# A change to a kernel

A Trainium2 kernel in Tile for eight cores. Each change is traced through the code before it is run; then its result is given, and at the end why.

## The inputs

From the reference program:

~~~python
D_MODEL = 1024
BATCH = 1
SEQ = 512
DEPTH = 4
N_MIXERS = 4
EPS = 1e-6
D_FF = 2816
FFN_CONV = 3
D_RNN = 1280
LRU_BLOCKS = 10
LRU_BLK = D_RNN // LRU_BLOCKS
LRU_CONV = 4
LRU_C = 8.0
D_INNER = 2 * D_MODEL
SSD_HEAD_DIM = 64
SSD_HEADS = D_INNER // SSD_HEAD_DIM
SSD_GROUPS = 4
SSD_HPG = SSD_HEADS // SSD_GROUPS
SSD_STATE = 128
SSD_CONV = 4
SSD_CHUNK = 128
SSD_GN = SSD_GROUPS * SSD_STATE
SSD_CONV_DIM = D_INNER + 2 * SSD_GN
SSD_IN = D_INNER + SSD_CONV_DIM + SSD_HEADS
SWA_HEAD_DIM = 64
SWA_Q_HEADS = D_MODEL // SWA_HEAD_DIM
SWA_KV_HEADS = 4
SWA_GQA = SWA_Q_HEADS // SWA_KV_HEADS
SWA_IN = (SWA_Q_HEADS + 2 * SWA_KV_HEADS) * SWA_HEAD_DIM
WINDOW = 128
SWA_BLOCK = 128
ROPE_THETA = 500000.0
ROT_DIM = SWA_HEAD_DIM // 4
HGRN_EXPAND = 128
HGRN_HEADS = D_MODEL // HGRN_EXPAND
HGRN_DK = HGRN_EXPAND
HGRN_DV = D_MODEL // HGRN_HEADS
HGRN_FD = HGRN_HEADS * HGRN_DK
HGRN_IN = 2 * HGRN_FD + 2 * D_MODEL
HGRN_CHUNK = 64
N_LRU = (DEPTH + 3) // 4
~~~

The reference program's inputs, by name, type and shape, before any split over the cores:

~~~text
x: bfloat16 [1, 512, 1024]
mix_norm: bfloat16 [4, 1024]
ffn_norm: bfloat16 [4, 1024]
ffn_w_up: bfloat16 [4, 1024, 5632]
ffn_conv_w: bfloat16 [4, 3, 5632]
ffn_conv_b: bfloat16 [4, 5632]
ffn_w_down: bfloat16 [4, 2816, 1024]
lru_w_in: bfloat16 [1, 1024, 2560]
lru_conv_w: bfloat16 [1, 4, 1280]
lru_conv_b: bfloat16 [1, 1280]
lru_w_gate: bfloat16 [1, 10, 128, 256]
lru_b_gate: bfloat16 [1, 10, 256]
lru_lambda: bfloat16 [1, 1280]
lru_w_out: bfloat16 [1, 1280, 1024]
ssd_w_in: bfloat16 [1, 1024, 5152]
ssd_conv_w: bfloat16 [1, 4, 3072]
ssd_conv_b: bfloat16 [1, 3072]
ssd_dt_bias: bfloat16 [1, 32]
ssd_a_log: bfloat16 [1, 32]
ssd_d: bfloat16 [1, 32]
ssd_norm: bfloat16 [1, 2048]
ssd_w_out: bfloat16 [1, 2048, 1024]
swa_w_in: bfloat16 [1, 1024, 1536]
swa_q_norm: bfloat16 [1, 64]
swa_k_norm: bfloat16 [1, 64]
swa_sinks: bfloat16 [1, 16]
swa_w_out: bfloat16 [1, 1024, 1024]
hgrn_w_in: bfloat16 [1, 1024, 4096]
hgrn_norm: bfloat16 [1, 128]
hgrn_w_out: bfloat16 [1, 1024, 1024]
hgrn_lower_bounds: bfloat16 [4, 1024]
~~~

## The kernel

This version passes the check below. Parts that the changes do not touch are left out, as marked.

~~~python
import math
import ml_dtypes
import numpy as np
import concourse.bass as bass
from concourse import mybir
ALL = ("core_a", "core_b", "hbm")
F32 = mybir.dt.float32
BF = mybir.dt.bfloat16
H16 = mybir.dt.float16
ACT = mybir.ActivationFunctionType
ALU = mybir.AluOpType
AX = mybir.AxisListType
EPS = 1e-6
HALO = 4
MANUAL = {mybir.EngineType.PE}
A2A, AG = 3.2, 2.9
LAG = 2
def input_shard_spec():
    return {
        "ffn_w_down": (None, ALL, None),
        "ssd_w_out": (None, ALL, None),
        "swa_w_out": (None, ALL, None),
        "hgrn_w_out": (None, ALL, None),
    }
def _tables():
# ... lines 26 to 46 left out
    fl["scanone"] = np.tile((np.arange(256) % 64 != 0).astype(np.float64)[None, :], (128, 1))
# ... lines 48 to 61 left out
def kernel(tc, ins, outs):
    nc = tc.nc
    tables = [(nc.inline_tensor(a, name=f"tab{i}_np"), a.shape[1], off) for i, (a, off) in enumerate(_tables())]
    NS = 2
    import contextlib
    es = contextlib.ExitStack()
    with es:
        def pool(name, bufs, **kw):
            return es.enter_context(tc.tile_pool(name=name, bufs=bufs, **kw))
        const = pool("const", 1)
        wpool = pool("w", 1)
        work = pool("work", 2)
        small = pool("small", 3)
        psA = pool("psA", 4, space=bass.MemoryType.PSUM)
        psB = pool("psB", 2, space=bass.MemoryType.PSUM)
        psC = pool("psC", 2, space=bass.MemoryType.PSUM)
        pid = nc.sync.partition_id()
# ... lines 79 to 83 left out
        warm = const.tile([128, 1], F32, name="warm")
        nc.vector.memset(warm[:], 1.0)
        nc.scalar.activation(warm[:], warm[:], ACT.Ln)
        tabs = [const.tile([128, n], F32 if i in (0, 3) else BF, name=f"tab{i}") for i, (_, n, _) in enumerate(tables)]
        for i in (1, 0):
            nc.scalar.dma_start(out=tabs[i][:], in_=tables[i][0][:, :])
        xres = [const.tile([128, 256], F32, name=f"xres{h}") for h in range(NS)]
        xin = const.tile([32, NS, 1024], BF, name="xin")
# ... lines 92 to 94 left out
        PN = const.tile([64, 128], BF, name="PN")
        nc.scalar.dma_start(out=PN[0:32, :], in_=ins["mix_norm"].rearrange("l (b p) -> (l b) p", p=128))
        nc.scalar.dma_start(out=PN[32:64, :], in_=ins["ffn_norm"].rearrange("l (b p) -> (l b) p", p=128))
        PL = const.tile([16, 128], BF, name="PL")
# ... lines 99 to 107 left out
        def wtile(name, shape, tag=None, bufs=1):
            return wpool.tile(shape, BF, name=name, tag=tag or name, bufs=bufs)
        def kview(ap):
            return ap.rearrange("(b p) c -> p b c", p=128)
# ... lines 112 to 124 left out
        PF = const.tile([16, 704], BF, name="PF")
# ... lines 126 to 131 left out
        PS = const.tile([27, 128], BF, name="PS")
# ... lines 133 to 146 left out
        brow = const.tile([128, 160], BF, name="brow")
# ... lines 148 to 151 left out
        nc.sync.dma_start(out=brow[:, 12:14], in_=ins["swa_sinks"][0, bass.ds(pid * 2, 2)].partition_broadcast(128))
        nc.sync.dma_start(out=brow[:, 16:80], in_=ins["swa_q_norm"][0, :].partition_broadcast(128))
        nc.sync.dma_start(out=brow[:, 80:144], in_=ins["swa_k_norm"][0, :].partition_broadcast(128))
        selrow = const.tile([128, 8], F32, name="selrow")
        selt = nc.inline_tensor(
            np.ascontiguousarray(
                (np.arange(8)[:, None] // 2 == np.arange(8)[None, :] // 2).astype(np.float32) / 512.0
            ),
            name="seltab",
        )
        nc.sync.dma_start(out=selrow[:], in_=selt[bass.ds(pid, 1), :].rearrange("o c -> (o c)").partition_broadcast(128))
        for i in (2, 3):
            nc.sync.dma_start(out=tabs[i][:], in_=tables[i][0][:, :])
        w_up, w_dn = [None] * 4, [None] * 4
        W = {}
# ... lines 167 to 169 left out
            def a():
                w_up[l] = wtile(f"w_up{l}", [128, 8, 704], "w_up", 2)
                w_dn[l] = wtile(f"w_dn{l}", [128, 3, 1024], "w_dn", 2)
                return [
                    (w_up[l][:, :, 0:352], wu[:, :, bass.ds(pid * 352, 352)]),
                    (w_dn[l][0:96, 2, :], wd[256:352, :]),
                ]
            def b():
                return [
                    (w_up[l][:, :, 352:704], wu[:, :, bass.ds(pid * 352 + 2816, 352)]),
                    (w_dn[l][:, 0:2, :], wd[0:256, :].rearrange("(b p) c -> p b c", p=128)),
                ]
# ... lines 182 to 185 left out
        def ssd_a():
            W["ssdc"] = t = wtile("w_ssdc", [128, 8, 512], "w_in", 2)
            return [
                (t[:, :, 0:256], sw[:, :, bass.ds(pid * 256 + 2048, 256)]),
                (t[:, :, 256:384], sw[:, :, bass.ds(g2 * 128 + 4096, 128)]),
                (t[:, :, 384:512], sw[:, :, bass.ds(g2 * 128 + 4608, 128)]),
            ]
        def ssd_b():
            W["ssdz"] = t = wtile("w_ssdz", [128, 8, 260], "w_z")
            W["ssdo"] = o = wtile("w_ssdo", [128, 2, 1024], "w_o", 2)
            return [
                (t[:, :, 0:256], sw[:, :, bass.ds(pid * 256, 256)]),
                (t[:, :, 256:260], sw[:, :, bass.ds(pid * 4 + 5120, 4)]),
                (o[:], ins["ssd_w_out"][0].rearrange("(b p) c -> p b c", p=128)),
            ]
        def swa_a():
            W["swa"] = t = wtile("w_swa", [128, 8, 256], "w_z")
            return [
                (t[:, :, 0:128], aw[:, :, bass.ds(pid * 128, 128)]),
                (t[:, :, 128:192], aw[:, :, bass.ds(g2 * 64 + 1024, 64)]),
            ]
        def swa_b():
            W["swao"] = o = wtile("w_swao", [128, 1, 1024], "w_o", 2)
            return [
                (W["swa"][:, :, 192:256], aw[:, :, bass.ds(g2 * 64 + 1280, 64)]),
                (o[:, 0, :], ins["swa_w_out"][0]),
            ]
        def hgrn_p(j):
            return (W["hg"][:, :, 128 * j : 128 * j + 128], hw[:, :, bass.ds(pid * 128 + 1024 * j, 128)])
        def hgrn_a():
            W["hg"] = wtile("w_hg", [128, 8, 512], "w_in", 2)
            return [hgrn_p(2), hgrn_p(3)]
        def hgrn_b():
            W["hgo"] = o = wtile("w_hgo", [128, 1, 1024], "w_o", 2)
            return [hgrn_p(1), hgrn_p(0), (o[:, 0, :], ins["hgrn_w_out"][0])]
        groups = [None, ffn_groups(0), (ssd_a, ssd_b), ffn_groups(1), (swa_a, swa_b), ffn_groups(2), (hgrn_a, hgrn_b), ffn_groups(3)]
        parts = {}
        def order(later, earlier, cls):
            tc.add_manual_dep(
                later.ins, earlier.ins.name, mybir.DependencyInfo(cls, mybir.DependencyReason.DATA), reason="pace"
            )
        def load(s, part, after, sl=None):
            if s > 7:
                return
            if (s, part) not in parts:
                parts[s, part] = groups[s][part]()
            todo = parts[s, part]
            todo = todo if sl is None else todo[0:1] if sl == 0 else todo[1:]
            for dst, src in todo:
                d = nc.sync.dma_start(out=dst, in_=src)
                if after is not None:
                    order(d, after, mybir.DependencyClass.Sync)
        def tb(nm):
            for t, (_, _, off) in zip(tabs, tables):
                if nm in off:
                    return t[:, off[nm][0] : off[nm][0] + off[nm][1]]
        identb, sel = tb("ident"), tb("sel")
        ident = const.tile([128, 128], H16, name="ident")
        nc.vector.tensor_copy(out=ident[:], in_=identb)
        mhalf = const.tile([128, 4], F32, name="mhalf")
        nc.vector.memset(mhalf[:], -0.5)
        ones256 = const.tile([128, 256], BF, name="ones256")
        nc.gpsimd.memset(ones256[:], 1.0)
        for h in range(NS):
            ps = psC.tile([128, 256], F32, name="psx", tag="c")
# ... lines 251 to 256 left out
        def rows_to_cols(P, n, name):
            t = const.tile([128, n], F32, name=name)
            tp = psC.tile([128, n], BF, name="tp", tag="c")
            nc.tensor.transpose(tp[:], P[:], identb[0:n, 0:n])
            nc.vector.tensor_copy(out=t[:], in_=tp[:])
            return t
        prmN = rows_to_cols(PN, 64, "prmN")
        def diags(name, cols, eng):
            t = work.tile([128, len(cols), 128], BF, name=name, tag="dg", bufs=2)
            for i, c in enumerate(cols):
                if eng is nc.vector:
                    nc.vector.tensor_scalar(t[:, i, :], identb, c, None, ALU.mult)
                else:
                    nc.gpsimd.tensor_tensor(out=t[:, i, :], in0=identb, in1=c.to_broadcast([128, 128]), op=ALU.mult)
            return t
        prmF = const.tile([128, 6, 16], F32, name="prmF")
        hc = const.tile([128, 8], F32, name="hc")
        Aneg = const.tile([128, 4], F32, name="Aneg")
        bro = const.tile([128, 160], F32, name="bro")
        qkw = const.tile([128, 3, 64], F32, name="qkw")
        C = {}
        def setup_ffn():
            nc.vector.memset(prmF[:], 0.0)
            tp = psC.tile([128, 6, 16], BF, name="tpF", tag="c")
            for b in range(2):
                for m in range(3):
                    n = 128 if m < 2 else 96
                    c = 352 * b + 128 * m
                    nc.tensor.transpose(tp[:n, 3 * b + m, :], PF[:, c : c + n], identb[0:16, 0:16])
            for b in range(2):
                nc.vector.tensor_copy(out=prmF[:, 3 * b : 3 * b + 2, :], in_=tp[:, 3 * b : 3 * b + 2, :])
                nc.vector.tensor_copy(out=prmF[0:96, 3 * b + 2, :], in_=tp[0:96, 3 * b + 2, :])
        def setup_late():
# ... lines 290 to 297 left out
            hb = const.tile([128, 8], F32, name="hb")
# ... lines 299 to 310 left out
        HT = [const.tile([128, 8, 512], H16, name=f"HT{i}") for i in range(2)]
        AB = [const.tile([128, 2, HALO + 512], H16, name=f"AB{i}") for i in range(6)]
        for t in AB:
            nc.gpsimd.memset(t[:, :, 0:HALO], 0.0)
        NR = 2
        rcv = [const.tile([128, 8, 256], H16, name=f"rcv{i}") for i in range(NR)]
        ssq_all = [const.tile([128, 8, 2], F32, name=f"ssqall{h}") for h in range(2)]
        fin = [HT[0][:, :, 256 * h : 256 * h + 256].bitcast(BF) for h in range(2)]
        shared = [t[:] for t in HT + rcv + ssq_all]
        cc = es.enter_context(
            tc.collective(replica_groups=[list(range(8))], shared_outs=shared, sems=2 * 8 * NS + 4 * NS)
        )
        nsem = [0]
        def sem():
            nsem[0] += 1
            return cc.sems[nsem[0] - 1]
        def norm_send(gcol, h, dst, gate=None, first=False):
            junk = work.tile([128, 256], BF, name="junk")
            ss = small.tile([128, 1], F32, name="ss")
            if first:
                sqx = work.tile([128, 256], F32, name="sqx", tag="acc1")
# ... lines 332 to 336 left out
            st = psC.tile([128, 1], F32, name="st", tag="c")
            nc.tensor.matmul(st[:], lhsT=tb("gsum"), rhs=ss[:], start=True, stop=True)
            ms = small.tile([128, 1], F32, name="ms")
            nc.vector.tensor_scalar(ms[:], st[:], EPS, None, ALU.add)
            rs = small.tile([128, 1], F32, name="rs")
            nc.gpsimd.tensor_tensor(out=rs[:], in0=ms[:], in1=mhalf[:, 0:1], op=ALU.pow)
            hb_ = work.tile([128, 256], H16, name="hbn")
            nc.vector.tensor_scalar(hb_[:], xres[h][:], rs[:], None, ALU.mult)
            yield 0.1, 1.5
            tp = psC.tile([128, 2, 128], H16, name="tpn", tag="c")
            for c in range(2):
                nc.tensor.transpose(tp[:, c, :], hb_[:, 128 * c : 128 * c + 128], ident[:])
            hs = work.tile([128, 8, 32], H16, name="hs")
# ... lines 350 to 358 left out
            inc = cc.remote_dma_broadcast_einops(o, hs[:], remote_sem=s, repeat="R p b f -> S p b (R f)")
            cc.wait_inc(s, inc, acquire=[o])
            if gate is not None:
                gate(last)
        def rr(gens):
            gens = list(gens)
            while gens:
                pe, lat = 0.0, 0.0
                for g in list(gens):
                    try:
                        p_, l_ = next(g)
                        pe, lat = pe + p_, max(lat, l_)
                    except StopIteration:
                        gens.remove(g)
                yield pe, lat
        def out_proj(kt, h):
            part = work.tile([128, 4, 2, 256], H16, name="part")
            for t in range(2):
                for n in range(2):
                    ps = psB.tile([128, 512], F32, name="pso", tag="b")
                    for i, (l, r) in enumerate(kt):
                        nc.tensor.matmul(
                            ps[:], lhsT=l[:, t::2], rhs=r[:, 512 * n : 512 * n + 512],
                            start=i == 0, stop=i == len(kt) - 1,
                        )
                    o = part[:, 2 * n : 2 * n + 2, t, :]
                    i_ = ps[:].rearrange("p (a b) -> p a b", a=2)
                    if n == 0:
                        nc.scalar.copy(out=o, in_=i_)
                    else:
                        nc.vector.tensor_copy(out=o, in_=i_)
                yield 0.3 * len(kt), 0.1
            r = rcv[h]
            s = sem()
            inc = cc.remote_dma_broadcast_einops(
                r[:], part[:].rearrange("p q t f -> p (q t f)"), remote_sem=s,
                rearrange="R (S a) (j f) -> S (j a) R f", sizes=dict(j=8),
            )
            cc.wait_inc(s, inc, acquire=[r[:]])
            return r
        def reduce_in(r, h):
            ps = psC.tile([128, 256], F32, name="psr", tag="c")
            for i in range(8):
                nc.tensor.matmul(ps[:], lhsT=ident[:], rhs=r[:, i, :], start=i == 0, stop=i == 7)
            return nc.vector.tensor_tensor(out=xres[h][:], in0=ps[:], in1=xres[h][:], op=ALU.add)
        def proj(ps, w, c0, m, src, h):
            for b in range(8):
                nc.tensor.matmul(
                    ps, lhsT=w[:, b, c0 : c0 + m], rhs=src[:, b, 256 * h : 256 * h + 256], start=b == 0, stop=b == 7
                )
        def proj_tok(ps, w, c0, n, src, tok):
            for b in range(8):
                nc.tensor.matmul(
                    ps, lhsT=src[:, b, tok : tok + 128], rhs=w[:, b, c0 : c0 + n], start=b == 0, stop=b == 7
                )
        def conv(ps, dg, nt, ab, h, bias=None, m=128):
            o = HALO + 256 * h - (nt - 1)
            for j in range(nt):
                nc.tensor.matmul(
                    ps, lhsT=dg[:m, j, :m], rhs=ab[:m, o + j : o + j + 256], start=j == 0, stop=j == nt - 1 and bias is None
                )
            if bias is not None:
                nc.tensor.matmul(ps, lhsT=bias, rhs=ones256[:], start=False, stop=True)
        def abh(i, h, m=128):
            return AB[i][:m, :, HALO + 256 * h : HALO + 256 * h + 256]
        def ffn_diags(l):
            return diags("dgF", [prmF[:, 3 * b + m, 3 * l + j : 3 * l + j + 1] for m in range(3) for b in range(2) for j in range(3)], nc.gpsimd)
        def ffn(l, h, src, dg):
            y = work.tile([128, 3, 256], H16, name="ffy")
            def up(m):
                n = 128 if m < 2 else 96
                ps = psA.tile([128, 2, 256], F32, name="psu", tag="a")
                for b in range(2):
                    proj(ps[:n, b, :], w_up[l], 352 * b + 128 * m, n, src, h)
                if m == 1:
                    nc.vector.tensor_copy(out=abh(3 + m, h, n), in_=ps[:n])
                else:
                    nc.scalar.copy(out=abh(3 + m, h, n), in_=ps[:n])
            def act(m):
                n = 128 if m < 2 else 96
                pv = psA.tile([128, 2, 256], F32, name="psv", tag="a")
                for b in (1, 0):
                    conv(pv[:n, b, :], dg[:, 6 * m + 3 * b : 6 * m + 3 * b + 3, :], 3, AB[3 + m][:, b, :], h, m=n)
                t = work.tile([128, 256], H16, name="th")
                nc.scalar.activation(t[:n], pv[:n, 1, :], ACT.Silu, bias=prmF[:n, 3 + m, 12 + l : 13 + l])
                nc.vector.scalar_tensor_tensor(
                    out=y[:n, m, :], in0=pv[:n, 0, :], scalar=prmF[:n, m, 12 + l : 13 + l], in1=t[:n],
                    op0=ALU.add, op1=ALU.mult,
                )
            up(0)
            yield 2.0, 0.0
            up(1)
            yield 2.0, 0.0
            act(0)
            yield 0.8, 0.0
            up(2)
            yield 2.0, 0.0
            act(1)
            yield 0.8, 0.0
            act(2)
            yield 0.8, 1.2
            return [(y[: (128 if m < 2 else 96), m, :], w_dn[l][: (128 if m < 2 else 96), m, :]) for m in range(3)]
        lru_state = const.tile([128, 2], F32, name="lst")
        def lru(h, src, dg):
            y = work.tile([128, 2, 256], H16, name="lruy")
            px = psA.tile([128, 2, 256], F32, name="psu", tag="a")
# ... lines 465 to 468 left out
            pgt = psA.tile([128, 2, 256], F32, name="psu", tag="a")
# ... lines 470 to 472 left out
            pv = psA.tile([128, 2, 256], F32, name="psv", tag="a")
            for s in range(2):
                conv(pv[:, s, :], dg[:, 7 * s : 7 * s + 4, :], 4, AB[0][:, s, :], h, bias=dg[:, 7 * s + 4, :])
            xc = work.tile([128, 2, 256], H16, name="xc", tag="h1")
# ... lines 477 to 479 left out
            for s in range(2):
                pg = psA.tile([128, 2, 256], F32, name="psv", tag="a")
# ... lines 482 to 486 left out
                t = work.tile([128, 2, 256], F32, name=f"tr{s}", tag="tr")
                nc.scalar.activation(t[:], pg[:], ACT.Tanh, scale=0.5)
                tr.append(t)
            a = work.tile([128, 2, 256], F32, name="la_", tag="w1")
            m = work.tile([128, 2, 256], F32, name="lm_", tag="w2")
# ... lines 492 to 495 left out
            sq = work.tile([128, 2, 256], F32, name="sq", tag="w3")
# ... lines 497 to 500 left out
            xg = work.tile([128, 2, 256], H16, name="xg", tag="h2")
# ... lines 502 to 505 left out
            ms = work.tile([128, 2, 256], H16, name="lms", tag="h3")
            nc.scalar.activation(ms[:], m[:], ACT.Sqrt, scale=-1.0, bias=1.0)
            w = work.tile([128, 2, 256], H16, name="lw_", tag="h4")
# ... lines 509 to 513 left out
            hs = work.tile([128, 2, 256], H16, name="lhs", tag="h5")
# ... lines 515 to 524 left out
        Sst = const.tile([128, 256], F32, name="Sst")
        nc.gpsimd.memset(Sst[:], 0.0)
        def ssd_diags():
            p = C["prmS"]
            return diags(
                "dgS", [p[:, c : c + 1] for i in range(4) for c in (4 * i, 4 * i + 1, 4 * i + 2, 4 * i + 3, 16 + i)], nc.gpsimd
            )
        def ssd(h, src, dg):
            w_ssdc, w_ssdz, w_ssdo = W["ssdc"], W["ssdz"], W["ssdo"]
            U, negU, Lst, ones, ssdmask = C["U"], C["negU"], C["Lst"], C["ones"], C["ssdmask"]
            xs = work.tile([128, 4, 256], H16, name="ssdx", tag="A")
            def up(q):
                ps = psA.tile([128, 2, 256], F32, name="psu", tag="a")
                for i in range(2):
                    proj(ps[:, i, :], w_ssdc, 256 * q + 128 * i, 128, src, h)
                if q == 0:
                    nc.vector.tensor_copy(out=abh(q, h), in_=ps[:])
                else:
                    nc.scalar.copy(out=abh(q, h), in_=ps[:])
            def cv(q):
                pv = psA.tile([128, 2, 256], F32, name="psv", tag="a")
                for i in range(2):
                    u = 5 * (2 * q + i)
                    conv(pv[:, i, :], dg[:, u : u + 4, :], 4, AB[q][:, i, :], h, bias=dg[:, u + 4, :])
                nc.scalar.activation(xs[:, 2 * q : 2 * q + 2, :], pv[:], ACT.Silu)
# ... lines 550 to 556 left out
            ssq = work.tile([128, 2], F32, name="ssq")
            gy = work.tile([128, 2, 256], F32, name="gy", tag="B")
            def hb4(ap):
                return ap.unsqueeze(2).to_broadcast([128, 4, 64])
            def gates(c):
                pz = psA.tile([128, 512], F32, name="psu", tag="a")
                proj_tok(pz[:, 0:260], w_ssdz, 0, 260, src, 256 * h + 128 * c)
                zt = work.tile([128, 256], F32, name="zt", tag="acc1")
                nc.scalar.activation(zt[:], pz[:, 0:256], ACT.Silu)
                dr = small.tile([128, 4], F32, name="dr")
                nc.vector.tensor_tensor(out=dr[:], in0=pz[:, 256:260], in1=bro[:, 0:4], op=ALU.add)
                return zt, dr
            def chunk(c, zt, dr):
                ch = slice(128 * c, 128 * c + 128)
                ab = small.tile([128, 4], F32, name="ab")
                nc.vector.scalar_tensor_tensor(out=ab[:], in0=dr[:], scalar=-1.0, in1=dr[:], op0=ALU.mult, op1=ALU.max)
                nc.scalar.activation(ab[:], ab[:], ACT.Exp, scale=-1.0)
                nc.scalar.activation(ab[:], ab[:], ACT.Ln, bias=1.0)
                dt = small.tile([128, 4], F32, name="dt")
                nc.vector.scalar_tensor_tensor(out=dt[:], in0=dr[:], scalar=0.0, in1=ab[:], op0=ALU.max, op1=ALU.add)
                dtA = small.tile([128, 4], H16, name="dtA")
                nc.vector.tensor_tensor(out=dtA[:], in0=dt[:], in1=Aneg[:], op=ALU.mult)
                dtAb = work.tile([128, 4, 128], H16, name="dtAb", tag="w1")
                nc.vector.tensor_copy(out=dtAb[:], in_=dtA[:].unsqueeze(2).to_broadcast([128, 4, 128]))
                tp = psC.tile([128, 3, 128], H16, name="tps", tag="c")
                for i in range(3):
                    nc.tensor.transpose(tp[:, i, :], xs[:, i, ch], ident[:])
                Xt = work.tile([128, 3, 128], H16, name="Xt", tag="h1")
                nc.vector.tensor_copy(out=Xt[:], in_=tp[:])
                yield 0.3, 2.0
                sg = psA.tile([128, 4, 128], F32, name="psu", tag="a")
# ... lines 588 to 593 left out
                cb = psC.tile([128, 128], F32, name="cb", tag="c")
                nc.tensor.matmul(cb[:], lhsT=xs[:, 2, ch], rhs=xs[:, 3, ch], start=True, stop=True)
                pc3 = psB.tile([128, 3, 4], F32, name="pc3", tag="b")
                nc.tensor.matmul(pc3[:, 0, :], lhsT=U, rhs=dtA[:], start=True, stop=True)
                nc.tensor.matmul(pc3[:, 1, :], lhsT=Lst, rhs=dtA[:], start=True, stop=True)
                nc.tensor.matmul(pc3[:, 2, :], lhsT=ones, rhs=dtA[:], start=True, stop=True)
                LT = work.tile([128, 4, 128], F32, name="LT", tag="tr")
                nc.scalar.activation(LT[:], sg[:], ACT.Exp)
                e3 = small.tile([128, 3, 4], F32, name="e3")
                nc.scalar.activation(e3[:], pc3[:], ACT.Exp)
                Xh = Xt[:, 0:2, :].rearrange("p a (b c) -> p (a b) c", c=64)
                xdt = work.tile([128, 4, 64], H16, name="xdt", tag="h2")
                nc.vector.tensor_tensor(out=xdt[:], in0=Xh, in1=hb4(dt[:]), op=ALU.mult)
                xd = work.tile([128, 4, 64], H16, name="xd", tag="h3")
                nc.gpsimd.tensor_tensor(out=xd[:], in0=Xh, in1=hb4(bro[:, 8:12]), op=ALU.mult)
                G = work.tile([128, 4, 128], H16, name="G", tag="w2")
# ... lines 610 to 612 left out
                xw = work.tile([128, 4, 64], H16, name="xw", tag="h4")
                nc.vector.tensor_tensor(out=xw[:], in0=xdt[:], in1=hb4(e3[:, 1, :]), op=ALU.mult)
                yield 0.8, 1.8
                sn = psB.tile([128, 4, 64], F32, name="sn", tag="b")
                nc.tensor.matmul(sn[:], lhsT=Xt[:, 2, :], rhs=xw[:], start=True, stop=True)
                Sb = work.tile([128, 256], H16, name="Sb", tag="Sb")
                nc.vector.tensor_copy(out=Sb[:], in_=Sst[:])
                yy = psA.tile([128, 2, 4, 64], F32, name="yy", tag="a")
# ... lines 621 to 627 left out
                yv = work.tile([128, 4, 64], F32, name="yv", tag="w3")
                nc.vector.tensor_tensor(out=yv[:], in0=yy[:, 0], in1=hb4(e3[:, 0, :]), op=ALU.mult)
                nc.vector.tensor_tensor(out=yv[:], in0=yy[:, 1], in1=yv[:], op=ALU.add)
                nc.vector.tensor_tensor(
                    out=gy[:, c, :], in0=yv[:].rearrange("p a b -> p (a b)"), in1=zt[:], op=ALU.mult
                )
                junk = work.tile([128, 256], BF, name="junk")
                nc.scalar.activation(junk[:], gy[:, c, :], ACT.Square, accum_out=ssq[:, c : c + 1])
            zd = []
            for c in range(2):
                zd.append(gates(c))
                yield 1.1, 0.0
            yield from rr([chunk(c, *zd[c]) for c in range(2)])
            s = sem()
            o = ssq_all[h]
            inc = cc.remote_dma_broadcast_einops(o[:], ssq[:], remote_sem=s, repeat="R p c -> S p R c")
            cc.wait_inc(s, inc, acquire=[o[:]])
            yield 0.0, 5.0
            pr = small.tile([128, 2, 8], F32, name="pr")
            nc.vector.tensor_tensor(
                out=pr[:], in0=o[:].rearrange("p r c -> p c r"),
                in1=selrow[:].unsqueeze(1).to_broadcast([128, 2, 8]), op=ALU.mult,
            )
            rs = small.tile([128, 2], F32, name="rs2")
            nc.vector.tensor_reduce(out=rs[:], in_=pr[:], axis=AX.X, op=ALU.add)
            nc.vector.tensor_scalar(rs[:], rs[:], EPS, None, ALU.add)
            nc.gpsimd.tensor_tensor(out=rs[:], in0=rs[:], in1=mhalf[:, 0:2], op=ALU.pow)
            y = work.tile([128, 2, 256], H16, name="ssdy", tag="C")
            yield 0.0, 2.0
            for c in range(2):
                yn = work.tile([128, 256], H16, name="yn", tag="h5")
                nc.vector.tensor_scalar(yn[:], gy[:, c, :], rs[:, c : c + 1], None, ALU.mult)
                tp = psC.tile([128, 2, 128], H16, name="tps", tag="c")
                for i in range(2):
                    nc.tensor.transpose(tp[:, i, :], yn[:, 128 * i : 128 * i + 128], ident[:])
                for i in range(2):
                    nc.scalar.activation(
                        y[:, i, 128 * c : 128 * c + 128], tp[:, i, :], ACT.Copy, scale=C["prmS"][:, 20 + i : 21 + i]
                    )
            yield 0.6, 0.8
            return [(y[:, i, :], w_ssdo[:, i, :]) for i in range(2)]
        KT = const.tile([64, 128 * 5], H16, name="KT")
        VV = const.tile([128, 5, 64], H16, name="VV")
# ... lines 671 to 673 left out
        def swa(h, src, dg):
            w_swa, w_swao, swamask, swamask0 = W["swa"], W["swao"], C["swamask"], C["swamask0"]
            y = work.tile([128, 256], H16, name="sway", tag="yb")
            def chunk(c):
                b = 2 * h + c
                pq = psA.tile([128, 512], F32, name="psu", tag="a")
# ... lines 680 to 682 left out
                sq = work.tile([128, 3, 64], F32, name="sq3", tag="acc0")
                nc.scalar.activation(sq[:], qk, ACT.Square)
                ms = small.tile([128, 3], F32, name="ms3")
# ... lines 686 to 688 left out
                qn = work.tile([128, 3, 64], F32, name="qn", tag="acc1")
                nc.vector.tensor_tensor(out=qn[:], in0=qk, in1=ms[:].unsqueeze(2).to_broadcast([128, 3, 64]), op=ALU.mult)
                nc.vector.tensor_tensor(out=qn[:], in0=qn[:], in1=qkw[:], op=ALU.mult)
                qr = work.tile([128, 3, 64], H16, name="qr")
# ... lines 693 to 695 left out
                r1 = small.tile([128, 3, 16], F32, name="r1")
                r2 = small.tile([128, 3, 16], F32, name="r2")
# ... lines 698 to 705 left out
                tp = psC.tile([64, 3, 128], H16, name="tps3", tag="c")
                for i in range(3):
                    nc.tensor.transpose(tp[:, i, :], qr[:, i, :], ident[:])
                qT = work.tile([64, 2, 128], H16, name="qT")
                nc.scalar.copy(out=qT[:], in_=tp[:, 0:2, :])
                nc.vector.tensor_copy(out=KT[:, 128 * (b + 1) : 128 * (b + 2)], in_=tp[:, 2, :])
                sc = psA.tile([128, 2, 256], F32, name="psu", tag="a")
# ... lines 713 to 721 left out
                mx = small.tile([128, 2], F32, name="mx")
                nc.vector.tensor_reduce(out=mx[:], in_=sc[:], axis=AX.X, op=ALU.max)
                nc.vector.tensor_tensor(out=mx[:], in0=mx[:], in1=sink, op=ALU.max)
                esk = small.tile([128, 2], F32, name="esk", tag="mx2")
                nc.vector.tensor_tensor(out=esk[:], in0=sink, in1=mx[:], op=ALU.subtract)
                nc.vector.tensor_scalar(mx[:], mx[:], -1.0, None, ALU.mult)
                pe = work.tile([128, 2, 256], F32, name="pe", tag="tr")
                den = small.tile([128, 2], F32, name="den")
# ... lines 730 to 736 left out
                pb = work.tile([128, 2, 256], H16, name="pb", tag="w1")
# ... lines 738 to 740 left out
                tq = psC.tile([128, 4, 128], H16, name="tpq", tag="c")
# ... lines 742 to 744 left out
                pT = work.tile([128, 4, 128], H16, name="pT", tag="w2")
                nc.vector.tensor_copy(out=pT[:], in_=tq[:])
                yield 0.3, 0.6
                po = psC.tile([128, 128], F32, name="po", tag="c")
# ... lines 749 to 758 left out
        km = const.tile([128, 4, 4, 64], BF, name="hkm")
        nc.gpsimd.memset(km[:], 0.0)
        Hst = const.tile([128, 128], F32, name="Hst")
        nc.gpsimd.memset(Hst[:], 0.0)
        CAP = 1e17
        def hgrn(h, src, dg):
            w_hg, w_hgo = W["hg"], W["hgo"]
            qk = work.tile([128, 2, 256], F32, name="hqk", tag="A")
            q, kk = qk[:, 0, :], qk[:, 1, :]
            mix = work.tile([128, 4, 256], H16, name="hmix", tag="B")
            v, sg = (mix[:, i, :].rearrange("p (c d) -> p c d", c=2) for i in range(2))
            qe, ke = mix[:, 2, :], mix[:, 3, :]
            for c in range(2):
                pv = psA.tile([128, 512], F32, name="psu", tag="a")
# ... lines 773 to 776 left out
            pq = psA.tile([128, 2, 256], F32, name="psu", tag="a")
            proj(pq[:, 1, :], w_hg, 128, 128, src, h)
            proj(pq[:, 0, :], w_hg, 0, 128, src, h)
            t = work.tile([128, 256], F32, name="hth", tag="th")
            nc.scalar.activation(t[:], pq[:, 1, :], ACT.Tanh, scale=0.5)
            nc.scalar.activation(q, pq[:, 0, :], ACT.Copy, scale=128.0 ** -0.5)
            f = work.tile([128, 256], F32, name="hf", tag="acc0")
# ... lines 784 to 787 left out
            cum = work.tile([128, 256], F32, name="hcum", tag="acc1")
# ... lines 789 to 793 left out
            e1 = work.tile([128, 256], F32, name="he1", tag="w2")
            nc.scalar.activation(e1[:], cum[:], ACT.Exp)
            nc.vector.tensor_tensor(out=qe, in0=e1[:], in1=q, op=ALU.mult)
            et = small.tile([128, 4], F32, name="het")
            nc.vector.tensor_copy(out=et[:], in_=e1[:].rearrange("p (c s) -> p c s", s=64)[:, :, 63])
            d2 = work.tile([128, 4, 64], F32, name="hd2", tag="w1")
# ... lines 800 to 805 left out
            d3 = work.tile([128, 16, 16], F32, name="hd3", tag="w3")
# ... lines 807 to 811 left out
            qm = work.tile([128, 256], BF, name="hqm", tag="hqm")
# ... lines 813 to 817 left out
            for i in range(4):
                n = 16 * (i + 1)
                d = work.tile([128, 4, 64], F32, name="hd4", tag="w3")
# ... lines 821 to 829 left out
            at = psC.tile([128, 2, 64], F32, name="hat", tag="c")
# ... lines 831 to 837 left out
            am = work.tile([128, 2, 64], H16, name="ham", tag="h4")
# ... lines 839 to 841 left out
            tk = psC.tile([128, 2, 128], H16, name="tps", tag="c")
            for c in range(2):
                nc.tensor.transpose(tk[:, c, :], ke[:, 128 * c : 128 * c + 128], ident[:])
            kt = work.tile([128, 2, 128], H16, name="hkt", tag="h2")
            nc.vector.tensor_copy(out=kt[:], in_=tk[:])
            yield 1.2, 0.8
            po = psA.tile([128, 2, 128], F32, name="hpo", tag="a")
            for c in range(4):
                r = slice(64 * (c % 2), 64 * (c % 2) + 64)
                Sb = work.tile([128, 128], H16, name="hSb", tag="Sb")
                nc.vector.tensor_copy(out=Sb[:], in_=Hst[:])
                nc.tensor.matmul(po[r, c // 2, :], lhsT=qe[:, 64 * c : 64 * c + 64], rhs=Sb[:], start=True, stop=False)
                nc.tensor.matmul(po[r, c // 2, :], lhsT=am[r, c // 2, :], rhs=v[r, c // 2, :], start=False, stop=True)
                ds = psC.tile([128, 128], F32, name="hds", tag="c")
                nc.tensor.matmul(ds[:], lhsT=kt[r, c // 2, :], rhs=v[r, c // 2, :], start=True, stop=True)
                nc.vector.scalar_tensor_tensor(
                    out=Hst[:], in0=Hst[:], scalar=et[:, c : c + 1], in1=ds[:], op0=ALU.mult, op1=ALU.add
                )
                yield 0.3, 0.5
            ss = small.tile([128, 2], F32, name="hss")
            o = work.tile([128, 2, 128], F32, name="ho", tag="C")
            nc.scalar.copy(out=o[:], in_=po[:])
            junk = work.tile([128, 256], BF, name="junk")
# ... lines 865 to 868 left out
            y = work.tile([128, 256], H16, name="hy", tag="yb")
            yn = work.tile([128, 2, 128], H16, name="hyn", tag="h3")
            yield 0.0, 1.8
            tp = psC.tile([128, 2, 128], H16, name="tps", tag="c")
# ... lines 873 to 887 left out
        lk = const.tile([128, 2], F32, name="lk")
        la = const.tile([128, 2], F32, name="la")
        lb_ = const.tile([128, 2], F32, name="lb_")
# ... lines 891 to 904 left out
        def setup(n):
            if n == 0:
                setup_ffn()
                dgs[1] = ffn_diags(0)
            elif n == 1:
                setup_late()
                dgs[2] = ssd_diags()
            elif n in (2, 4, 6):
                dgs[n + 1] = ffn_diags(n // 2)
        def compute(n, h):
            l, sub = n // 2, n % 2
            kt = yield from (mixers[l](h, HT[sub], dgs.get(n)) if sub == 0 else ffn(l, h, HT[sub], dgs[n]))
            if h == 0:
                setup(n)
            r = yield from out_proj(kt, h)
            yield 0.0, A2A
            return r
        def finish(n, h, r):
            l, sub = n // 2, n % 2
            C["add"] = a = reduce_in(r, h)
            tgt = (n + 1, 1) if h == 0 else (n + 2, 0)
            load(*tgt, a, 0)
            if n == 7:
                ob = work.tile([128, 256], BF, name="ob", tag="junk")
                nc.vector.tensor_copy(out=ob[:], in_=xres[h][:])
                s = sem()
                inc = cc.remote_dma_broadcast_einops(fin[h], ob[:], remote_sem=s, repeat="R p f -> S p R f")
                cc.wait_inc(s, inc, acquire=[fin[h]])
                return
            yield from norm_send(
                32 + 8 * l if sub == 0 else 8 * (l + 1), h, HT[1 - sub], gate=lambda i: load(*tgt, i, 1)
            )
            yield 0.25, AG
        def stream(h):
            for n in range(8):
                r = yield from compute(n, h)
                yield from finish(n, h, r)
# ... lines 942 to 967 left out
~~~

## The check

Each version is built for the chip and then run in the instruction-level simulator with its race detector on. The run must end, and the outputs must be finite and agree with the reference within bounds. A version can fail by a data race, a semaphore race, a deadlock, NaN or inf, wrong values, a read of memory that it has not written, or a refusal by the build. The simulator fills memory that was never written with NaN and refuses most reads of bytes that still belong to an earlier tile. Tile gives a tile its slot at its first write; tiles of one tag take their slots in the order in which the code first writes them, while other ready work may be reordered; a deadlock over slots is found when the kernel is built.

## Change 1, to the kernel above

~~~diff
--- before.py
+++ after.py
@@ -152,14 +152,6 @@
         nc.sync.dma_start(out=brow[:, 12:14], in_=ins["swa_sinks"][0, bass.ds(pid * 2, 2)].partition_broadcast(128))
         nc.sync.dma_start(out=brow[:, 16:80], in_=ins["swa_q_norm"][0, :].partition_broadcast(128))
         nc.sync.dma_start(out=brow[:, 80:144], in_=ins["swa_k_norm"][0, :].partition_broadcast(128))
-        selrow = const.tile([128, 8], F32, name="selrow")
-        selt = nc.inline_tensor(
-            np.ascontiguousarray(
-                (np.arange(8)[:, None] // 2 == np.arange(8)[None, :] // 2).astype(np.float32) / 512.0
-            ),
-            name="seltab",
-        )
-        nc.sync.dma_start(out=selrow[:], in_=selt[bass.ds(pid, 1), :].rearrange("o c -> (o c)").partition_broadcast(128))
         for i in (2, 3):
             nc.sync.dma_start(out=tabs[i][:], in_=tables[i][0][:, :])
         w_up, w_dn = [None] * 4, [None] * 4
@@ -244,6 +236,8 @@
         nc.vector.tensor_copy(out=ident[:], in_=identb)
         mhalf = const.tile([128, 4], F32, name="mhalf")
         nc.vector.memset(mhalf[:], -0.5)
+        phalf = const.tile([128, 2], F32, name="phalf")
+        nc.vector.memset(phalf[:], 0.5)
         ones256 = const.tile([128, 256], BF, name="ones256")
         nc.gpsimd.memset(ones256[:], 1.0)
         for h in range(NS):
@@ -313,10 +307,9 @@
         for t in AB:
             nc.gpsimd.memset(t[:, :, 0:HALO], 0.0)
         NR = 2
-        rcv = [const.tile([128, 8, 256], H16, name=f"rcv{i}") for i in range(NR)]
-        ssq_all = [const.tile([128, 8, 2], F32, name=f"ssqall{h}") for h in range(2)]
+        rcv = [const.tile([128, 8, 258], H16, name=f"rcv{i}") for i in range(NR)]
         fin = [HT[0][:, :, 256 * h : 256 * h + 256].bitcast(BF) for h in range(2)]
-        shared = [t[:] for t in HT + rcv + ssq_all]
+        shared = [t[:] for t in HT + rcv]
         cc = es.enter_context(
             tc.collective(replica_groups=[list(range(8))], shared_outs=shared, sems=2 * 8 * NS + 4 * NS)
         )
@@ -371,8 +364,13 @@
                     except StopIteration:
                         gens.remove(g)
                 yield pe, lat
-        def out_proj(kt, h):
-            part = work.tile([128, 4, 2, 256], H16, name="part")
+        def out_proj(kt, h, rms=None):
+            nf = 256 if rms is None else 258
+            part = work.tile([128, 4, 2, nf], H16, name="part")
+            if rms is not None:
+                nc.gpsimd.tensor_copy(
+                    out=part[:, :, :, 256:258], in_=rms[:].unsqueeze(1).unsqueeze(3).to_broadcast([128, 4, 2, 2])
+                )
             for t in range(2):
                 for n in range(2):
                     ps = psB.tile([128, 512], F32, name="pso", tag="b")
@@ -381,25 +379,39 @@
                             ps[:], lhsT=l[:, t::2], rhs=r[:, 512 * n : 512 * n + 512],
                             start=i == 0, stop=i == len(kt) - 1,
                         )
-                    o = part[:, 2 * n : 2 * n + 2, t, :]
+                    o = part[:, 2 * n : 2 * n + 2, t, 0:256]
                     i_ = ps[:].rearrange("p (a b) -> p a b", a=2)
                     if n == 0:
                         nc.scalar.copy(out=o, in_=i_)
                     else:
                         nc.vector.tensor_copy(out=o, in_=i_)
-                yield 0.3 * len(kt), 0.1
-            r = rcv[h]
+                    yield 0.3 * len(kt), 0.1
+            r = rcv[h][:, :, 0:nf]
             s = sem()
             inc = cc.remote_dma_broadcast_einops(
-                r[:], part[:].rearrange("p q t f -> p (q t f)"), remote_sem=s,
+                r, part[:].rearrange("p q t f -> p (q t f)"), remote_sem=s,
                 rearrange="R (S a) (j f) -> S (j a) R f", sizes=dict(j=8),
             )
-            cc.wait_inc(s, inc, acquire=[r[:]])
+            cc.wait_inc(s, inc, acquire=[r])
             return r
         def reduce_in(r, h):
             ps = psC.tile([128, 256], F32, name="psr", tag="c")
+            grouped = r.shape[2] == 258
+            if grouped:
+                q = small.tile([128, 4, 2], F32, name="rq")
+                rs = small.tile([128, 4], F32, name="rs4")
+                rv = r[:, :, 256].rearrange("p (g c) -> p g c", c=2)
+                nc.vector.tensor_tensor(out=q[:], in0=rv, in1=rv, op=ALU.mult)
+                nc.vector.tensor_reduce(out=rs[:], in_=q[:], axis=AX.X, op=ALU.add)
+                nc.vector.tensor_scalar(rs[:], rs[:], 0.5, EPS * 2.0**-12, ALU.mult, ALU.add)
+                nc.gpsimd.tensor_tensor(out=rs[:], in0=rs[:], in1=mhalf[:], op=ALU.pow)
+                dg = work.tile([128, 4, 128], H16, name="dgR", tag="w4")
+                for g in range(4):
+                    nc.vector.tensor_scalar(dg[:, g, :], ident[:], rs[:, g : g + 1], None, ALU.mult)
             for i in range(8):
-                nc.tensor.matmul(ps[:], lhsT=ident[:], rhs=r[:, i, :], start=i == 0, stop=i == 7)
+                nc.tensor.matmul(
+                    ps[:], lhsT=dg[:, i // 2, :] if grouped else ident[:], rhs=r[:, i, 0:256], start=i == 0, stop=i == 7
+                )
             return nc.vector.tensor_tensor(out=xres[h][:], in0=ps[:], in1=xres[h][:], op=ALU.add)
         def proj(ps, w, c0, m, src, h):
             for b in range(8):
@@ -554,30 +566,32 @@
             cv(0)
             cv(1)
             yield 2.6, 0.0
-            ssq = work.tile([128, 2], F32, name="ssq")
-            gy = work.tile([128, 2, 256], F32, name="gy", tag="B")
+            gy = work.tile([128, 2, 256], H16, name="gy", tag="B")
             def hb4(ap):
                 return ap.unsqueeze(2).to_broadcast([128, 4, 64])
+            dr = small.tile([128, 2, 4], F32, name="dr")
+            zs = []
             def gates(c):
                 pz = psA.tile([128, 512], F32, name="psu", tag="a")
                 proj_tok(pz[:, 0:260], w_ssdz, 0, 260, src, 256 * h + 128 * c)
                 zt = work.tile([128, 256], F32, name="zt", tag="acc1")
                 nc.scalar.activation(zt[:], pz[:, 0:256], ACT.Silu)
-                dr = small.tile([128, 4], F32, name="dr")
-                nc.vector.tensor_tensor(out=dr[:], in0=pz[:, 256:260], in1=bro[:, 0:4], op=ALU.add)
-                return zt, dr
-            def chunk(c, zt, dr):
-                ch = slice(128 * c, 128 * c + 128)
-                ab = small.tile([128, 4], F32, name="ab")
+                nc.vector.tensor_tensor(out=dr[:, c, :], in0=pz[:, 256:260], in1=bro[:, 0:4], op=ALU.add)
+                zs.append(zt)
+            def steps():
+                ab = small.tile([128, 2, 4], F32, name="ab")
                 nc.vector.scalar_tensor_tensor(out=ab[:], in0=dr[:], scalar=-1.0, in1=dr[:], op0=ALU.mult, op1=ALU.max)
                 nc.scalar.activation(ab[:], ab[:], ACT.Exp, scale=-1.0)
                 nc.scalar.activation(ab[:], ab[:], ACT.Ln, bias=1.0)
-                dt = small.tile([128, 4], F32, name="dt")
+                dt = small.tile([128, 2, 4], F32, name="dt")
                 nc.vector.scalar_tensor_tensor(out=dt[:], in0=dr[:], scalar=0.0, in1=ab[:], op0=ALU.max, op1=ALU.add)
-                dtA = small.tile([128, 4], H16, name="dtA")
-                nc.vector.tensor_tensor(out=dtA[:], in0=dt[:], in1=Aneg[:], op=ALU.mult)
+                dtA = small.tile([128, 2, 4], H16, name="dtA")
+                nc.vector.tensor_tensor(out=dtA[:], in0=dt[:], in1=Aneg[:].unsqueeze(1).to_broadcast([128, 2, 4]), op=ALU.mult)
+                return dt, dtA
+            def chunk(c, zt, dt, dtA):
+                ch = slice(128 * c, 128 * c + 128)
                 dtAb = work.tile([128, 4, 128], H16, name="dtAb", tag="w1")
-                nc.vector.tensor_copy(out=dtAb[:], in_=dtA[:].unsqueeze(2).to_broadcast([128, 4, 128]))
+                nc.vector.tensor_copy(out=dtAb[:], in_=dtA.unsqueeze(2).to_broadcast([128, 4, 128]))
                 tp = psC.tile([128, 3, 128], H16, name="tps", tag="c")
                 for i in range(3):
                     nc.tensor.transpose(tp[:, i, :], xs[:, i, ch], ident[:])
@@ -594,16 +608,16 @@
                 cb = psC.tile([128, 128], F32, name="cb", tag="c")
                 nc.tensor.matmul(cb[:], lhsT=xs[:, 2, ch], rhs=xs[:, 3, ch], start=True, stop=True)
                 pc3 = psB.tile([128, 3, 4], F32, name="pc3", tag="b")
-                nc.tensor.matmul(pc3[:, 0, :], lhsT=U, rhs=dtA[:], start=True, stop=True)
-                nc.tensor.matmul(pc3[:, 1, :], lhsT=Lst, rhs=dtA[:], start=True, stop=True)
-                nc.tensor.matmul(pc3[:, 2, :], lhsT=ones, rhs=dtA[:], start=True, stop=True)
+                nc.tensor.matmul(pc3[:, 0, :], lhsT=U, rhs=dtA, start=True, stop=True)
+                nc.tensor.matmul(pc3[:, 1, :], lhsT=Lst, rhs=dtA, start=True, stop=True)
+                nc.tensor.matmul(pc3[:, 2, :], lhsT=ones, rhs=dtA, start=True, stop=True)
                 LT = work.tile([128, 4, 128], F32, name="LT", tag="tr")
                 nc.scalar.activation(LT[:], sg[:], ACT.Exp)
                 e3 = small.tile([128, 3, 4], F32, name="e3")
                 nc.scalar.activation(e3[:], pc3[:], ACT.Exp)
                 Xh = Xt[:, 0:2, :].rearrange("p a (b c) -> p (a b) c", c=64)
                 xdt = work.tile([128, 4, 64], H16, name="xdt", tag="h2")
-                nc.vector.tensor_tensor(out=xdt[:], in0=Xh, in1=hb4(dt[:]), op=ALU.mult)
+                nc.vector.tensor_tensor(out=xdt[:], in0=Xh, in1=hb4(dt), op=ALU.mult)
                 xd = work.tile([128, 4, 64], H16, name="xd", tag="h3")
                 nc.gpsimd.tensor_tensor(out=xd[:], in0=Xh, in1=hb4(bro[:, 8:12]), op=ALU.mult)
                 G = work.tile([128, 4, 128], H16, name="G", tag="w2")
@@ -628,44 +642,35 @@
                 yv = work.tile([128, 4, 64], F32, name="yv", tag="w3")
                 nc.vector.tensor_tensor(out=yv[:], in0=yy[:, 0], in1=hb4(e3[:, 0, :]), op=ALU.mult)
                 nc.vector.tensor_tensor(out=yv[:], in0=yy[:, 1], in1=yv[:], op=ALU.add)
-                nc.vector.tensor_tensor(
-                    out=gy[:, c, :], in0=yv[:].rearrange("p a b -> p (a b)"), in1=zt[:], op=ALU.mult
-                )
-                junk = work.tile([128, 256], BF, name="junk")
-                nc.scalar.activation(junk[:], gy[:, c, :], ACT.Square, accum_out=ssq[:, c : c + 1])
-            zd = []
+                nc.vector.scalar_tensor_tensor(
+                    out=gy[:, c, :], in0=yv[:].rearrange("p a b -> p (a b)"), scalar=2.0**-6, in1=zt[:], op0=ALU.mult, op1=ALU.mult
+                )
             for c in range(2):
-                zd.append(gates(c))
+                gates(c)
                 yield 1.1, 0.0
-            yield from rr([chunk(c, *zd[c]) for c in range(2)])
-            s = sem()
-            o = ssq_all[h]
-            inc = cc.remote_dma_broadcast_einops(o[:], ssq[:], remote_sem=s, repeat="R p c -> S p R c")
-            cc.wait_inc(s, inc, acquire=[o[:]])
-            yield 0.0, 5.0
-            pr = small.tile([128, 2, 8], F32, name="pr")
-            nc.vector.tensor_tensor(
-                out=pr[:], in0=o[:].rearrange("p r c -> p c r"),
-                in1=selrow[:].unsqueeze(1).to_broadcast([128, 2, 8]), op=ALU.mult,
-            )
-            rs = small.tile([128, 2], F32, name="rs2")
-            nc.vector.tensor_reduce(out=rs[:], in_=pr[:], axis=AX.X, op=ALU.add)
-            nc.vector.tensor_scalar(rs[:], rs[:], EPS, None, ALU.add)
-            nc.gpsimd.tensor_tensor(out=rs[:], in0=rs[:], in1=mhalf[:, 0:2], op=ALU.pow)
+            dts, dtAs = steps()
+            yield from rr([chunk(c, zs[c], dts[:, c, :], dtAs[:, c, :]) for c in range(2)])
+            yield 0.0, 1.5
             y = work.tile([128, 2, 256], H16, name="ssdy", tag="C")
-            yield 0.0, 2.0
+            y2 = work.tile([128, 2, 256], BF, name="ssdy2", tag="hqm")
             for c in range(2):
-                yn = work.tile([128, 256], H16, name="yn", tag="h5")
-                nc.vector.tensor_scalar(yn[:], gy[:, c, :], rs[:, c : c + 1], None, ALU.mult)
                 tp = psC.tile([128, 2, 128], H16, name="tps", tag="c")
                 for i in range(2):
-                    nc.tensor.transpose(tp[:, i, :], yn[:, 128 * i : 128 * i + 128], ident[:])
+                    nc.tensor.transpose(tp[:, i, :], gy[:, c, 128 * i : 128 * i + 128], ident[:])
                 for i in range(2):
-                    nc.scalar.activation(
-                        y[:, i, 128 * c : 128 * c + 128], tp[:, i, :], ACT.Copy, scale=C["prmS"][:, 20 + i : 21 + i]
+                    nc.vector.tensor_scalar(
+                        y[:, i, 128 * c : 128 * c + 128], tp[:, i, :], C["prmS"][:, 20 + i : 21 + i], None, ALU.mult
                     )
-            yield 0.6, 0.8
-            return [(y[:, i, :], w_ssdo[:, i, :]) for i in range(2)]
+                nc.scalar.activation(y2[:, :, 128 * c : 128 * c + 128], tp[:], ACT.Square)
+            yield 0.6, 0.7
+            q2 = psC.tile([128, 2], F32, name="q2", tag="c")
+            for t in range(2):
+                for i in range(2):
+                    nc.tensor.matmul(q2[:, t : t + 1], lhsT=y2[:, i, t::2], rhs=ones256[:, 0:1], start=i == 0, stop=i == 1)
+            rms = small.tile([128, 2], F32, name="rms")
+            nc.vector.tensor_scalar(rms[:], q2[:], 1.0 / 256, None, ALU.mult)
+            nc.gpsimd.tensor_tensor(out=rms[:], in0=rms[:], in1=phalf[:], op=ALU.pow)
+            return [(y[:, i, :], w_ssdo[:, i, :]) for i in range(2)], rms
         KT = const.tile([64, 128 * 5], H16, name="KT")
         VV = const.tile([128, 5, 64], H16, name="VV")
         nc.gpsimd.memset(KT[:, 0:128], 0.0)
@@ -845,19 +850,22 @@
             kt = work.tile([128, 2, 128], H16, name="hkt", tag="h2")
             nc.vector.tensor_copy(out=kt[:], in_=tk[:])
             yield 1.2, 0.8
+            ds = [psA.tile([128, 2, 128], F32, name=f"hds{p}", tag="a") for p in range(2)]
+            for c in range(4):
+                r = slice(64 * (c % 2), 64 * (c % 2) + 64)
+                nc.tensor.matmul(ds[c % 2][:, c // 2, :], lhsT=kt[r, c // 2, :], rhs=v[r, c // 2, :], start=True, stop=True)
+            Sb = work.tile([128, 4, 128], H16, name="hSb", tag="w4")
+            for c in range(4):
+                nc.scalar.copy(out=Sb[:, c, :], in_=Hst[:])
+                nc.vector.scalar_tensor_tensor(
+                    out=Hst[:], in0=Hst[:], scalar=et[:, c : c + 1], in1=ds[c % 2][:, c // 2, :], op0=ALU.mult, op1=ALU.add
+                )
+            yield 0.3, 2.2
             po = psA.tile([128, 2, 128], F32, name="hpo", tag="a")
             for c in range(4):
                 r = slice(64 * (c % 2), 64 * (c % 2) + 64)
-                Sb = work.tile([128, 128], H16, name="hSb", tag="Sb")
-                nc.vector.tensor_copy(out=Sb[:], in_=Hst[:])
-                nc.tensor.matmul(po[r, c // 2, :], lhsT=qe[:, 64 * c : 64 * c + 64], rhs=Sb[:], start=True, stop=False)
+                nc.tensor.matmul(po[r, c // 2, :], lhsT=qe[:, 64 * c : 64 * c + 64], rhs=Sb[:, c, :], start=True, stop=False)
                 nc.tensor.matmul(po[r, c // 2, :], lhsT=am[r, c // 2, :], rhs=v[r, c // 2, :], start=False, stop=True)
-                ds = psC.tile([128, 128], F32, name="hds", tag="c")
-                nc.tensor.matmul(ds[:], lhsT=kt[r, c // 2, :], rhs=v[r, c // 2, :], start=True, stop=True)
-                nc.vector.scalar_tensor_tensor(
-                    out=Hst[:], in0=Hst[:], scalar=et[:, c : c + 1], in1=ds[:], op0=ALU.mult, op1=ALU.add
-                )
-                yield 0.3, 0.5
             ss = small.tile([128, 2], F32, name="hss")
             o = work.tile([128, 2, 128], F32, name="ho", tag="C")
             nc.scalar.copy(out=o[:], in_=po[:])
@@ -916,8 +924,9 @@
             kt = yield from (mixers[l](h, HT[sub], dgs.get(n)) if sub == 0 else ffn(l, h, HT[sub], dgs[n]))
             if h == 0:
                 setup(n)
-            r = yield from out_proj(kt, h)
-            yield 0.0, A2A
+            kt, rms = kt if isinstance(kt, tuple) else (kt, None)
+            r = yield from out_proj(kt, h, rms)
+            yield 0.0, A2A if rms is None else A2A + 2.0
             return r
         def finish(n, h, r):
             l, sub = n // 2, n % 2
~~~

### Trace

1. Hunks in order.
   - `selrow`/`seltab` and their DMA are removed.
   - `phalf` [128,2]=0.5 is added.
   - `rcv` goes to [128,8,258]; `ssq_all` is dropped, also from `shared`.
   - `out_proj` takes `rms`; `part` has 256 or 258 columns, a GpSimd copy fills 256:258, and the yield moves into the inner loop.
   - `reduce_in` gains `rq`, `rs4` and `dgR` (tag w4) and uses diagonal matmul weights.
   - `ssd`: fp16 `gy` scaled by 2^-6; `dr`, `ab`, `dt`, `dtA` are batched as [128,2,4]; the ssq exchange is removed; `y2` (tag hqm), `q2` (tag c) and `rms` are added; a tuple is returned.
   - `hgrn`: two `ds` tiles in psA, `Sb` [128,4,128] in tag w4, `po` later.
   - `compute` unpacks the tuple.

2. Removed exchange. `s = sem()`, the broadcast, the wait and every printed reader of `ssq_all` and `selrow` go together. `cc` still holds 2·8·2+4·2 = 40 semaphores. Printed users now are 16 in `out_proj`, 2 in `finish` at n=7, plus those of `norm_send`; `sem()` only counts upwards, so two fewer calls cannot alias. No wait is orphaned.

3. Does the rms column reach the right row? `lhsT=l[:, t::2]` makes partition p of `part[:, q, t]` hold token 2p+t. `q2[:, t : t + 1]` uses `y2[:, i, t::2]`, so `rms[p,t]` is for the same token 2p+t. `unsqueeze(1).unsqueeze(3)` gives [128,1,2,1], broadcast to [128,4,2,2]: the same value in all four column blocks q. Flattened, 4·2·258 = 2064 = j·f with j=8, so f=258 and j=2q+t. Source partition is 16S+a and the destination row is (j a), so column 256 of `r[:, R, :]` is rank R's rms for that row's token. First (j=0,a=0), middle (j=3,a=5) and last (j=7,a=15) rows all agree.

4. Group arithmetic. Each core has 256 of the group's 512 channels. `rms` = sqrt(sum/256). `rv` pairs ranks (2g,2g+1); the old `selt` paired `//2` likewise. (rms0²+rms1²)·0.5 is the mean over 512 of (gy/64)². EPS·2^-12 scales epsilon by the same 64². The weight `prmS[:,20+i]` goes into `y` only, while `y2` squares unweighted `tp`. Result: gy·w/rms(gy), as before, since out-projection is linear per rank and `dg[:, i // 2, :]` scales rank i.

5. Can the fp16 diagonal overflow? The largest `rs` is 1/sqrt(1e-6·2^-12) = 64000, below 65504. Off-diagonal entries are 0·rs = 0. `q` squares into F32, and the reduce is F32. Small gy values lose a few fp16 bits, but 0.01/64 = 1.6e-4 is still normal. `rms` of zero to the power 0.5 is 0. No infinity follows; rounding is a residual doubt, as bounds are not printed.

6. `out_proj` for n other than ssd: nf=256, `r = rcv[h][:, :, 0:256]`, a strided slice with pitch 258. `fin` is also a strided view of a shared tile used as destination, so the passed form covers slices; einops shapes are [128,8,256] on both sides. `acquire=[r]` covers all reads `r[:, i, 0:256]`. For ssd nf=258, and column 256 lies inside the acquired slice. Columns 256:258 are read only when `r.shape[2] == 258`, so never-written bytes are not read.

7. Is `rcv[h]` overwritten while a slow core still reads it? The new Vector read goes `rv`→`q`→`rs`→`dg`→matmuls→`xres`→`norm_send`. A peer's next out-projection for h needs that broadcast, so the new read finishes before it, exactly on the chain that protects the PE reads. The ordering closes through data.

8. New operands. GpSimd ops touch `part`, `rms`, `rs4`, `mhalf`, `phalf`: all SBUF, none PSUM. The Vector scale of `tp` reads one PSUM tensor with an SBUF scalar. ACT's Square also reads `tp`; the Trainium skill's PSUM page says even two reads by different engines collide in one bank, but both are on one tile and Tile orders same-bank pairs. `q2` writes columns t=0 then t=1 in one bank; the second `start` clears bits, not data, and group t=0 has ended. Matmul operands are BF/BF there and fp16/fp16 in `reduce_in`.

9. Batched steps. `gates(0)` and `gates(1)` write `dr[:,0,:]` and `dr[:,1,:]` before `steps()` reads all of `dr`. `chunk` receives access patterns, and the printed uses drop `[:]`. `dt` and `dtA` come one per half with bufs 3. `zt` has two acc1 slots as before, freed by the respective `gy` write. Some chunk lines are left out and not judged.

10. hgrn `ds`. c=0: rows 0:64 to ds[0][:,0]; c=1: rows 64:128 to ds[1][:,0]; c=2: rows 0:64 to ds[0][:,1]; c=3: rows 64:128 to ds[1][:,1]. Could different row tiles hit one bank? Each parity has its own tile, hence its own bank; that is the separation the Trainium skill asks for in its PSUM collision section. `start` at c=2 does not erase c=0's finished data.

11. hgrn state. `Sb[:, c, :]` copies `Hst` before update c; c=0 is the incoming state, c=3 sees three updates, and `Hst` ends after four. RAW and WAR between ACT and Vector on `Hst` are tracked. Back-to-back `po` groups: c=0 in partitions 0:64, c=1 in 64:128, so half-row `am` matmuls of unlike row groups land in different quadrants; the c=2 group follows c=0's in the same quadrants with the same row half.

12. Slots. psA has four: ds[0], ds[1] are first written in that order and freed by the four updates, which need no later psA tile; `po` follows. `Sb` in w4 is written before `po` and freed by its matmuls. `dgR` is freed by `reduce_in`'s matmuls, `q2` by the rms scale, `y2` by the q2 matmuls. The extra yields fall after evacuation of `ps`. `part` has two slots, one per stream. No circular wait appears.

13. Space: w4, if new, adds 2 KiB; hqm adds 1 KiB; `part` and `rcv` about 128 B; `ssq_all` and `selrow` leave. The total cannot be formed with lines missing.

14. Forecast: no fault found. The riskiest new access is the Vector read of `r[:, :, 256]`, closed by `cc.wait_inc(s, inc, acquire=[r])` over 258 columns and by the chain through `xres`. Residual doubts are SBUF space and fp16 rounding.

Verdict before the run: it passes the check (chance of passing: 81 in 100).

### Result

The version passed the check.

## Why change 1 passed

A near version deadlocked:

~~~text
concourse.bass_interp.DeadlockException: Deadlock detected!
Tile dgF_2688 (needed by I-2689, InstTensorTensor from kernel.py::262) is waiting for a slot of tag 'dg' of pool 'work' (bufs=2); all of that tag's slots are held by dgF_1321, dgF_1951.
Tile ssdy2_1251 (needed by I-1257, InstActivation from kernel.py::661) is waiting for a slot of tag 'h1' of pool 'work' (bufs=2); all of that tag's slots are held by Xt_1240, Xt_1248.
Tile cb_1271 (needed by I-1272, InstMatmult from kernel.py::606) is waiting for a slot of tag 'c' of pool 'psC' (bufs=2); all of that tag's slots are held by tps_1252, tps_1258.
[cut]
~~~

From that version to this one (the hunks that bear on the fault; 5 others are left out):

~~~diff
--- before.py
+++ after.py
@@ -650,5 +653,5 @@
             yield 0.0, 1.5
             y = work.tile([128, 2, 256], H16, name="ssdy", tag="C")
-            y2 = work.tile([128, 2, 256], BF, name="ssdy2", tag="h1")
+            y2 = work.tile([128, 2, 256], BF, name="ssdy2", tag="hqm")
             for c in range(2):
                 tp = psC.tile([128, 2, 128], H16, name="tps", tag="c")
~~~

The easiest place to break was the slot of `y2`. `cv`, `chunk` and the closing transposes of the two streams share the pools, and `work` and `psC` have two buffers per tag.

The near version put `ssdy2` in tag `h1`, the tag of `Xt`. Its message says `ssdy2_1251` waits for `h1`, held by `Xt_1240` and `Xt_1248`, and `cb_1271` waits for tag `c`, held by `tps_1252` and `tps_1258`. The message does not name streams, but the numbers do: within one `ssd` call every `Xt` and `cb` comes before `ssdy2`, so `cb_1271`, numbered after `ssdy2_1251`, and the `Xt` tiles still held belong to one stream, and `ssdy2` with its two `tps` to the other.

The cycle follows from the code. In the printed lines `Xt` is last read by the `sn` matmul, after `G`, which comes after `cb`. `cb` needs a slot that the `tps` tiles hold. The first `tps` is released only after `ACT.Square` reads it, and that instruction writes `ssdy2`, which needs `h1`. The waiting `dgF_2688` is likely a consequence.

The rule is Tile's: as the check states, a slot is taken at first write; it is freed after the last access, and the message shows tiles waiting while others hold the slots.

Here `tag="hqm"` breaks the ring. In the printed lines only `hqm` of `hgrn` and `ssdy2` use it, so the Square need not wait for `Xt`; the `tps` slots then free for `cb`. `y2` itself is freed by the `q2` matmuls.

On a chip. No chip run of this version is shown, and a pass in the simulator leaves that open.

The trace in hindsight. The forecast was right. Step 12 decided it, but only in part: it frees `y2` "by the q2 matmuls" and says "No circular wait appears", without asking which tiles hold tag `c` while the Square waits, or why `y2` may not share `Xt`'s tag. Step 14 ranked the read of `r[:, :, 256]` as the riskiest access; the near run failed at the slot choice instead.

No step states a falsehood. The sums recount: 40 semaphores, 2064 columns, 64000 for the largest `rs`, 2 KiB, 1 KiB and 128 B. Step 13 left the tag `w4` and the total open; the result settles that space suffices and that the fp16 rounding stays inside the bounds. Steps 2 and 9 touch partly left-out code and said so, or kept to printed calls.

To carry over. When a new tile joins a tag used earlier in an interleaved stream, check that the instruction first writing it does not hold a PSUM slot that the tag's present holders need before they can be released.
